# A change to a kernel

A Trainium2 kernel in raw Bass. Each change is traced through the code before it is run; then its result is given, and at the end why.

## The inputs

From the reference program:

~~~python
D_MODEL = 1024
BATCH = 1
SEQ = 512
DEPTH = 1
GRID_W = 64
CTX_LEN = 256
H_RET = 4
RET_DK = 128
RET_DV = 128
RET_W = H_RET * RET_DV
H_GDN = 4
GDN_DK = 128
GDN_DV = 128
GDN_W = H_GDN * GDN_DV
SHORT_CONV = 3
CHUNK = 128
ROPE_BASE = 10000.0
N_STATE = 2 * RET_W + 2 * GDN_W + 4 * H_GDN
N_QUERY = 2 * RET_W + 2 * GDN_W + 2 * D_MODEL
N_IN = N_STATE + N_QUERY
N_EXPERTS = 64
TOP_K = 8
N_GROUPS = 8
TOPK_GROUPS = 4
D_EXPERT = 256
D_SHARED = 256
ROUTED_SCALE = 2.5
EXPERT_BLOCK = 128
EPS = 1e-6
D_MIX = D_MODEL
CONV_CH = D_MIX // 2
CONV_WIDTH = 31
N_HEADS = 8
HEAD_DIM = (D_MIX - CONV_CH) // N_HEADS
ATTN_W = N_HEADS * HEAD_DIM
NA_ROWS = 8
NA_COLS = 16
QB_W = 16
KB_W = 32
N_EXPERTS_2 = 16
D_EXPERT_2 = 2048
EC_FACTOR = 2
N_MOD = 6
NEG_INF = -1e30
W_IN_COLS = 2 * CONV_CH + 3 * ATTN_W
_drawn_inputs = setup_inputs
def setup_inputs(seed=0):
    out = dict(first_inputs(seed))
    for name, value in second_inputs(seed + 1).items():
        if name != "x":
            out[name + "_2"] = value
    return out
def setup_inputs(seed=0):
    import zlib
    import numpy as np
    out = dict(_drawn_inputs(seed))
    spreads = {}
    factors = {'norm_mix_post': 3.65,
     'norm_ffn_post': 5.486,
     'ret_gn_w': 4.362,
     'gdn_norm_w': 4.1,
     'ctx_2': 3.268,
     'b_mod_2': 4.5,
     'norm_mix_g_2': 8.0,
     'conv_b_2': 8.0,
     'conv_ln_g_2': 8.0,
     'conv_ln_b_2': 8.0,
     'rpb_2': 8.0,
     'norm_ffn_g_2': 8.0}
    for name, (base, spread) in spreads.items():
        noise = np.random.default_rng([zlib.crc32(name.encode()), seed]).standard_normal(out[name].shape)
        drawn = base * np.exp(spread * noise) if base else spread * noise
        out[name] = jnp.asarray(drawn.astype(out[name].dtype))
    for name, factor in factors.items():
        out[name] = (out[name] * factor).astype(out[name].dtype)
    return out
~~~

## The kernel

This version passes the check below. Parts that the changes do not touch are left out, as marked.

~~~python
from contextlib import ExitStack
import concourse.bass as bass
import numpy as np
from concourse import mybir
ALU = mybir.AluOpType
ACT = mybir.ActivationFunctionType
F32 = mybir.dt.float32
I32 = mybir.dt.int32
U32 = mybir.dt.uint32
AX = mybir.AxisListType.X
EPS = 1e-6
NX, NC = 4, 2
# ... lines 13 to 54 left out
    cols, at = {}, 0
# ... lines 56 to 64 left out
    def up(self, *step):
        self.n += self.unit
        assert self.total is None or self.n <= self.table[step], (step, self.n)
        if self.total is None:
            self.table[step] = self.n
        return self.sem, self.unit
    def at(self, *step):
        return self.sem, self.table[step] if self.total is not None else 0
    def now(self):
        return self.sem, self.n
# ... lines 75 to 93 left out
        self.arena, self.at, self.hi = arena, lo, hi
# ... lines 95 to 107 left out
class Kernel:
    W = 53100
    def __init__(self, nc, ctx, I, out):
        self.nc, self.I, self.out = nc, I, out
        self.S = Signals(nc, ctx)
        self.arena = ctx.enter_context(nc.sbuf_tensor("arena", [128, self.W], F32))
        self.ps = [ctx.enter_context(nc.psum_tensor(f"b{i}", [128, 512], F32)) for i in range(8)]
        cst = Area(self.arena, 0, self.W)
        self.CT = cst(NCONST)
        self.C = {k: self.CT[:, a:a + n] for k, (a, n) in CCOLS.items()}
        self.ident = self.C["ident"]
        self.C["iota64"] = self.C["iota"][:, 0:64]
        self.X0 = cst.at
        self.X = cst(4096).rearrange("p (t d) -> p t d", t=4)
        self.R0 = cst.at
        self.G1, self.A2, self.S2, self.G2 = cst(1024), cst(1024), cst(1024), cst(1024)
# ... lines 124 to 127 left out
        self.HT = ar(8 * 768).rearrange("p (k n) -> p k n", k=8)
# ... lines 129 to 140 left out
    def tiny(self, n):
        self.small_at += n
        assert self.small_at <= 1024
        return self.small[:, self.small_at - n:self.small_at]
class Norm:
    def __init__(self, K, name, tiles, bufs, trash, ssc, dstT, banks, shared=True):
        self.shared = shared
        self.K, self.name, self.tiles, self.bufs, self.trash = K, name, tiles, bufs, trash
        self.ssc, self.dstT, self.banks = ssc, dstT, banks
        S = K.S
        self.mm, self.dve, self.act, self.pool = S("norm_mm"), S("norm_dve"), S("norm_act"), S("norm_pool")
    def bank(self, i, half):
        return self.K.ps[self.banks[(2 * i + half) % len(self.banks)]]
    def square(self, e, i):
        n, r = self.name, self.ssc[:, i:i + 1]
        e.wait_ge(*self.act.now())
        e.activation(self.trash, self.tiles[i][0], ACT.Square, accum_out=r).then_inc(*self.act.up(n, "sq", i))
        e.wait_ge(*self.act.at(n, "sq", i))
# ... lines 159 to 161 left out
        src, A, _, _ = self.tiles[i]
# ... lines 163 to 168 left out
    def shift(self, e, i):
        n, b = self.name, self.bufs[i % len(self.bufs)]
        e.wait_ge(*self.dve.at(n, "scaled", i))
        e.tensor_tensor(b, b, self.tiles[i][2], ALU.add).then_inc(*(self.pool if self.shared else self.dve).up(n, "row", i))
    def row(self, e, i):
        e.wait_ge(*(self.pool if self.shared else self.dve).at(self.name, "row", i))
    def transpose(self, e, i):
        n, nb, N = self.name, len(self.bufs), len(self.banks)
        self.row(e, i)
        for half in range(2):
            before = 2 * i + half - N
            if before >= 0:
                e.wait_ge(*(self.dve if self.shared and before % 2 else self.act).at(n, *self.last(before % 2), before // 2))
# ... lines 182 to 192 left out
    def out_dve(self, e, i):
        n, col = self.name, self.tiles[i][3]
        e.wait_ge(*self.mm.at(n, i, 1))
        e.tensor_copy(self.dstT[:, 4:8, col:col + 128], heads(self.bank(i, 1)[:, :])).then_inc(*self.dve.up(n, "out", i))
# ... lines 197 to 211 left out
    def shifts(self, e):
        for i in range(len(self.tiles)):
            self.shift(e, i)
# ... lines 215 to 225 left out
        self.K, self.name, self.rows, self.gains, self.banks = K, name, rows, gains, banks
        S = K.S
        self.mm, self.dve, self.act = S("rows_mm"), S("rows_dve"), S("rows_act")
    def spread(self, e, n):
        N = len(self.banks)
        _, j, sel, _, _ = self.rows[n]
# ... lines 232 to 241 left out
        dst, _, _, gain, _ = self.rows[n]
# ... lines 243 to 248 left out
        dst, _, _, gain, plus = self.rows[n]
# ... lines 250 to 261 left out
def first_rows(K):
    S, C, I, ps, msb = K.S, K.C, K.I, K.ps, K.msb
    ar = K.area(K.keep1)
    A1x, S1x, A1c, S1c = ar(1024), ar(1024), ar(1024), ar(1024)
# ... lines 266 to 273 left out
    mm, dve, act_ = S("first_mm"), S("first_dve"), S("first_act")
# ... lines 275 to 279 left out
    K.norm1, K.first_mm = norm, mm
    def sp(e):
# ... lines 282 to 286 left out
        e.dma_start(K.CT, I["consts"]).then_inc(*came_const.up())
        e.dma_start(cx, I["ctx"].rearrange("(t p) d -> p t d", p=128)).then_inc(*came_cx.up("first"))
    def act(e):
# ... lines 290 to 292 left out
        e.dma_start(K.X, I["x"].rearrange("(t p) d -> p t d", p=128)).then_inc(*came_x.up("first"))
# ... lines 294 to 338 left out
def projections(K):
    S, C, I, ps, HT = K.S, K.C, K.I, K.ps, K.HT
    ar = K.area(K.keep1)
    K.FM = FM = ar(12 * 772).rearrange("p (b n) -> p b n", b=12)
    K.RK = RK = ar(3072).rearrange("p (t n) -> p t n", t=6)
    K.RV = RV = ar(3072).rearrange("p (t n) -> p t n", t=6)
    K.RQ = RQ = ar(2048).rearrange("p (t n) -> p t n", t=4)
    GABf = ar(96)
    K.GAB = GABf.rearrange("p (t n) -> p t n", t=6)
    K.keep2 = ar.at
# ... lines 349 to 355 left out
    K.lg, K.alog, K.dtb = lgs[:, 0:8], lgs[:, 8:16], lgs[:, 16:24]
    came_w = [S.dma("win0"), S.dma("win1")]
    came_ab, came_cw, came_lg = S.dma("wab"), S.dma("convw"), S.dma("decays")
    mm, dve, act_, pool_ = S("proj_mm"), S("proj_dve"), S("proj_act"), S("proj_pool")
    K.proj_act, K.proj_dve, K.proj_pool, K.came_lg = act_, dve, pool_, came_lg
    SC = 128.0 ** -0.5
    groups = []
    for ci, (kind, b0) in enumerate((("g", 0), ("v", 4), ("q", 8)), 1):
# ... lines 364 to 387 left out
        for i, (kind, ci, dst, where, _) in enumerate(groups):
# ... lines 389 to 461 left out
    K.wrq, K.came_wrq = wr[0], came_w[0]
    K.rope_k = Rope(K, "k", RK)
    K.rope_q = Rope(K, "q", RQ)
    return pe, dve_, act, pool, sp
class Rope:
    def __init__(self, K, name, M):
        C, S = K.C, K.S
# ... lines 469 to 487 left out
class ModRows:
    def __init__(self, K, mring, mres):
        S, I = K.S, K.I
        self.K, self.mring = K, mring
# ... lines 492 to 497 left out
        self.mm, self.dve = S("modrow_mm"), S("modrow_dve")
# ... lines 499 to 507 left out
        _, bm, _, b, dst = self.blocks[j]
# ... lines 509 to 537 left out
def by_heads(K):
    S, FM, ps = K.S, K.FM, K.ps
    ar = K.area(K.keep2)
    ar(128), ar(36)
    K.KT = KT = ar(3072).rearrange("p (h n) -> p h n", h=4)
    K.QT = QT = ar(2048).rearrange("p (h n) -> p h n", h=4)
    K.KM = KM = ar(3072).rearrange("p (t n) -> p t n", t=6)
    K.VM = VM = ar(3072).rearrange("p (t n) -> p t n", t=6)
    K.keep3 = ar.at
# ... lines 547 to 550 left out
    mm, dve, act_, pool_ = S("heads_mm"), S("heads_dve"), S("heads_act"), S("heads_pool")
    K.heads_mm, K.heads_dve, K.heads_act, K.heads_pool = mm, dve, act_, pool_
# ... lines 553 to 593 left out
    def act(e):
        e.wait_ge(*K.proj_dve.end())
        for i in range(len(groups)):
            if i == N_TM:
                for name, r in (("k", rk), ("q", rq)):
                    e.wait_ge(*dve.at("sum", name))
# ... lines 600 to 604 left out
    def l2(e, name, M, tiles, r):
        n = tiles * 4
        m3 = M.rearrange("p t (h d) -> p (t h) d", h=4)
        e.wait_ge(*pool_.at("sq", name))
        e.tensor_reduce(r, sqs[:, 0:n * 128].rearrange("p (a d) -> p a d", d=128), AX, ALU.add).then_inc(*dve.up("sum", name))
# ... lines 610 to 629 left out
    def pool(e):
        e.wait_ge(*mm.at(N_TM - 1))
        e.wait_ge(*K.proj_act.end())
        for name, M, tiles, last in (("k", KM, 6, 11), ("q", GQ, 4, 15)):
# ... lines 634 to 637 left out
            if name == "q":
                e.wait_ge(*dve.at("sum", "k"))
            e.tensor_tensor(sqs[:, 0:n * 128].rearrange("p (a d) -> p a d", d=128), m3, m3, ALU.mult).then_inc(*pool_.up("sq", name))
# ... lines 641 to 646 left out
def all_of(e, *signals):
    for s in signals:
        e.wait_ge(*s.end())
def retention(K):
    S, C, ps = K.S, K.C, K.ps
# ... lines 652 to 662 left out
    K.keep4 = ar.at
    ra = K.area(K.R0, K.R0 + 4096)
    K.RO = RO = ra(2048).rearrange("p (t n) -> p t n", t=4)
    K.GO = ra(2048).rearrange("p (t n) -> p t n", t=4)
# ... lines 667 to 669 left out
    K.LA = LA = K.tiny(48).rearrange("p (t n) -> p t n", t=6)
    K.BE = BE = K.tiny(48).rearrange("p (t n) -> p t n", t=6)
# ... lines 672 to 674 left out
    mm, dve, act_, pool_ = S("ret_mm"), S("ret_dve"), S("ret_act"), S("ret_pool")
    K.ret = (mm, dve, act_, pool_)
    orders = ((4, 5, 0, 1, 2, 3), (5, 4, 3, 2, 1, 0))
# ... lines 678 to 680 left out
    bank = {g: ps[i % 7] for i, g in enumerate(groups)}
# ... lines 682 to 725 left out
    def act(e):
# ... lines 727 to 736 left out
        for i, g in enumerate(T):
            if i % 2 == 0:
                e.wait_ge(*mm.at(*g))
                dst = (RKT if g[0] == "kt" else RQT)[:, :, g[1] * 128:g[1] * 128 + 128]
                e.activation(dst, heads(bank[g][:, :]), ACT.Copy).then_inc(*act_.up("out", g))
# ... lines 742 to 747 left out
        for t in range(4):
            e.wait_ge(*mm.at("o", t))
            e.activation(RO[:, t, :], bank["o", t][:, :], ACT.Copy).then_inc(*act_.up("o", t))
    def dve_(e):
# ... lines 752 to 755 left out
        e.tensor_tensor(DT, DT, per_col(C["up"], 4), ALU.mult).then_inc(*dve.up("dt", 0))
# ... lines 757 to 759 left out
        for i, g in enumerate(T):
            if i % 2 == 1:
                e.wait_ge(*mm.at(*g))
                dst = (RKT if g[0] == "kt" else RQT)[:, :, g[1] * 128:g[1] * 128 + 128]
                e.tensor_copy(dst, heads(bank[g][:, :])).then_inc(*dve.up("out", g))
# ... lines 765 to 806 left out
        for t in range(4):
# ... lines 808 to 810 left out
            e.tensor_tensor(SCO[t % 2], bank["sc", t][:, :], DT.rearrange("p h n -> p (h n)"), ALU.mult).then_inc(*dve.up("scored", t))
# ... lines 812 to 825 left out
def delta_rule(K):
    S, C, ps = K.S, K.C, K.ps
# ... lines 828 to 839 left out
    mm, dve, act_, pool_ = S("gdn_mm"), S("gdn_dve"), S("gdn_act"), S("gdn_pool")
    K.gdn = (mm, dve, act_, pool_)
    K.modrows = rows
# ... lines 843 to 877 left out
    bank = {x: ps[i % 7] for i, x in enumerate(order)}
    before = {x: order[i - 7] for i, x in enumerate(order) if i >= 7}
# ... lines 880 to 909 left out
    def pe_small(e, n, u):
        s, d, t = units[n]
        B = sets[n % 3]
        X, XT, P, BT = B["XX"][:, 0:256], B["XX"][:, 256:512], B["A"][:, 0:256], B["BT"]
# ... lines 914 to 941 left out
    def pe_large(e, n, u):
        s, d, t = units[n]
        B = sets[n % 3]
# ... lines 945 to 1000 left out
    def act_small(e, n, kind, lv):
        s, d, t = units[n]
        B = sets[n % 3]
# ... lines 1004 to 1012 left out
    def act_large(e, n, ph):
        s, d, t = units[n]
        B = sets[n % 3]
        if ph == 0:
            left(e, n)
            e.wait_ge(*mm.at(n, "G"))
            e.activation(B["EG"], bank[n, "G"][:, :], ACT.Exp).then_inc(*act_.up(n, "EG"))
# ... lines 1020 to 1035 left out
        elif ph == 17 and t < 4 and first[t] == n:
            e.wait_ge(*mm.at(n, "O"))
            e.activation(GO[:, t, :], bank[n, "O"][:, :], ACT.Copy).then_inc(*act_.up(n, "O"))
# ... lines 1039 to 1049 left out
    def dve_small(e, n, ph):
        s, d, t = units[n]
        B = sets[n % 3]
        XX = B["XX"]
# ... lines 1054 to 1062 left out
        elif 4 <= ph < 12 and ph % 2:
            u = ("XX", (ph - 3) // 2)
            e.wait_ge(*mm.at(n, u))
            e.tensor_tensor(XX, XX, bank[n, u][:, :], ALU.subtract).then_inc(*dve.up(n, u))
# ... lines 1067 to 1078 left out
    def dve_large(e, n, ph):
        s, d, t = units[n]
        B = sets[n % 3]
        be = BE[:, t, d * 4:d * 4 + 4]
        endc = 127 if d == 0 else 0
        if ph == 0:
            left(e, n)
            e.wait_ge(*mm.at(n, "g"))
            e.tensor_copy(B["g"], bank[n, "g"][:, 0:4]).then_inc(*dve.up(n, "g"))
# ... lines 1088 to 1103 left out
        elif ph == 3 and t < 4:
            e.wait_ge(*mm.at(n, "Q"))
            e.wait_ge(*pool_.at(n, "ET"))
            e.tensor_tensor(B["ET"], bank[n, "Q"][:, :], B["ET"], ALU.mult).then_inc(*dve.up(n, "Q"))
# ... lines 1108 to 1113 left out
        elif ph == 16:
            e.wait_ge(*mm.at(n, "V"))
            e.tensor_copy(B["vn"], bank[n, "V"][:, :]).then_inc(*dve.up(n, "V"))
        elif ph == 17:
            if t < 4 and first[t] != n:
                e.wait_ge(*mm.at(n, "O"))
                e.wait_ge(*act_.at(first[t], "O"))
                e.tensor_tensor(GO[:, t, :], GO[:, t, :], bank[n, "O"][:, :], ALU.add).then_inc(*dve.up(n, "O"))
# ... lines 1122 to 1125 left out
                    e.tensor_copy(S_[d], p[:, :]).then_inc(*dve.up(n, "S"))
# ... lines 1127 to 1130 left out
                    e.tensor_tensor(S_[d], S_[d], p[:, :], ALU.add).then_inc(*dve.up(n, "S"))
# ... lines 1132 to 1138 left out
    def pool_small(e, n, ph):
        s, d, t = units[n]
        B = sets[n % 3]
# ... lines 1142 to 1157 left out
    def pool_large(e, n, ph):
        s, d, t = units[n]
        B = sets[n % 3]
# ... lines 1161 to 1173 left out
def mixer_out(K):
    S, C, I, ps, HT, X = K.S, K.C, K.I, K.ps, K.HT, K.X
# ... lines 1176 to 1188 left out
    K.KFc = KFc = RYf[:, 0:1024].rearrange("p (b n) -> p b n", b=4)
    K.VTc = VTc = RYf[:, 1024:2048].rearrange("p (t n) -> p t n", t=2)
    K.A1x, K.S1x = GYf[:, 0:1024], GYf[:, 1024:2048]
    cbufs = [GT[:, i, 1024:2048] for i in range(2)]
    K.ss2 = ss2 = K.tiny(20)
    K.H2T = K.area(K.base1)(4096).rearrange("p (k n) -> p k n", k=8)
    r1, r2, r3 = K.tiny(16), K.tiny(16), K.tiny(16)
    K.ssm = ssm = K.tiny(12)
# ... lines 1197 to 1204 left out
    mm, dve, act_, pool_ = S("out_mm"), S("out_dve"), S("out_act"), S("out_pool")
    K.mix = (mm, dve, act_, pool_)
    K.came_rows = came_rows
# ... lines 1208 to 1218 left out
    K.norm2, K.rows_first2 = norm, rows2
    came_cx, came_gain2, K.came_h2 = S.dma("cx2"), S.dma("gains2"), S.dma("h2rows")
# ... lines 1221 to 1225 left out
    bank = {g: ps[i % 8] for i, g in enumerate(groups)}
# ... lines 1227 to 1235 left out
    def sp(e):
        all_of(e, *K.gdn)
        all_of(e, K.modrows.mm, K.modrows.dve)
        e.dma_start(gw2, I["gnw"]).then_inc(*came_gnw.up())
        for n in range(10):
# ... lines 1241 to 1247 left out
            if n == 4:
                e.wait_ge(*dve.at("sums"))
                e.dma_start(X, I["x"].rearrange("(t p) d -> p t d", p=128)).then_inc(*came_x.up("again"))
# ... lines 1251 to 1256 left out
        all_of(e, K.modrows.out)
# ... lines 1258 to 1264 left out
    def pe(e):
        all_of(e, *K.gdn[1:])
        all_of(e, K.modrows.dve)
        for i, g in enumerate(groups):
            if i >= 8:
                evacuated(e, groups[i - 8])
            p = bank[g]
            if g[0] == "gate":
# ... lines 1273 to 1276 left out
                for k in range(8):
                    x = e.matmul(p[:, :], HT[:, k, hs(t)], w[:, k, :], start=(k == 0), stop=(k == 7))
            elif g[0] in ("ryt", "gyt"):
# ... lines 1280 to 1283 left out
                for h in range(4):
                    x = e.transpose(p[:, hs(h)], (RO if g[0] == "ryt" else GO)[:, g[1], hs(h)], K.ident)
# ... lines 1286 to 1296 left out
            else:
                _, t, half = g
                e.wait_ge(*dve.at("merged", t, 1))
                for q in range(4):
                    x = e.transpose(p[:, hs(q)], GT[:, t, hs(half * 4 + q)], K.ident)
# ... lines 1302 to 1364 left out
    def act(e):
        all_of(e, *K.gdn)
        for n in range(6):
            for t in range(4):
                e.wait_ge(*mm.at("gate", n, t))
                dst = (RG, GZ)[n][:, t, :] if n < 2 else GT[:, t, (n - 2) * 512:(n - 1) * 512]
                e.activation(dst, bank["gate", n, t][:, :], ACT.Silu if n < 2 else ACT.Sigmoid).then_inc(*act_.up("gate", n, t))
# ... lines 1372 to 1375 left out
        for kind, dst in (("ryt", RYT), ("gyt", GYT)):
            for t in (0, 2):
                e.wait_ge(*mm.at(kind, t))
                e.activation(dst[:, :, hs(t)], heads(bank[kind, t][:, :]), ACT.Copy).then_inc(*act_.up(kind, t))
        for t in range(4):
            e.wait_ge(*mm.at("mt", t, 0))
            e.activation(MT[:, 0:4, hs(t)], heads(bank["mt", t, 0][:, :]), ACT.Copy).then_inc(*act_.up("mt", t, 0))
# ... lines 1383 to 1387 left out
        for t in range(4):
# ... lines 1389 to 1394 left out
            e.activation(RGf[:, 0:1024], O, ACT.Square, accum_out=ssm[:, t:t + 1]).then_inc(*act_.up("sq", t))
# ... lines 1396 to 1425 left out
    def dve_(e):
        all_of(e, *K.gdn)
# ... lines 1428 to 1433 left out
        e.tensor_tensor(q1, RO3, RO3, ALU.mult).then_inc(*dve.up("sq"))
        e.wait_ge(*dve.now())
        e.tensor_reduce(r2, q1, AX, ALU.add).then_inc(*dve.up("sum"))
        e.wait_ge(*pool_.at("sq"))
# ... lines 1438 to 1449 left out
        for kind, dst in (("ryt", RYT), ("gyt", GYT)):
            for t in (1, 3):
                e.wait_ge(*mm.at(kind, t))
                e.tensor_copy(dst[:, :, hs(t)], heads(bank[kind, t][:, :])).then_inc(*dve.up(kind, t))
        e.wait_ge(*act_.at("gate", 5, 3))
        for t in range(4):
            for c in range(2):
                for kind, at in (("ro", 0), ("go", 1024)):
                    cs = slice(at + c * 512, at + (c + 1) * 512)
                    e.wait_ge(*mm.at(kind, t, c))
                    e.tensor_tensor(GT[:, t, cs], GT[:, t, cs], bank[kind, t, c][:, :], ALU.mult).then_inc(*dve.up(kind, t, c))
                cs = slice(c * 512, (c + 1) * 512)
# ... lines 1462 to 1464 left out
        for t in range(4):
            e.wait_ge(*mm.at("mt", t, 1))
            e.tensor_copy(MT[:, 4:8, hs(t)], heads(bank["mt", t, 1][:, :])).then_inc(*dve.up("mt", t, 1))
# ... lines 1468 to 1472 left out
        for t in range(4):
# ... lines 1474 to 1479 left out
            e.tensor_tensor(X[:, t, :], X[:, t, :], O, ALU.add).then_inc(*dve.up("x", t))
# ... lines 1481 to 1485 left out
            if t == 1:
                norm_c.out_dve(e, 0)
            if t == 2:
                norm_c.out_dve(e, 1)
            if t:
                norm.scale(e, t - 1)
            if t > 1:
                norm.out_dve(e, t - 2)
        norm.scale(e, 3)
        rows2.take_dve(e, 3)
        norm.out_dve(e, 2)
        norm.out_dve(e, 3)
    def pool(e):
        all_of(e, *K.gdn)
        e.tensor_tensor(q2, GO3, GO3, ALU.mult).then_inc(*pool_.up("sq"))
# ... lines 1501 to 1509 left out
        norm_c.shifts(e)
        norm.shifts(e)
# ... lines 1512 to 1518 left out
def experts(K):
    S, C, I, ps = K.S, K.C, K.I, K.ps
# ... lines 1521 to 1526 left out
    for _ in range(3):
        GUB.append(ar(4096).rearrange("p (k n) -> p k n", k=8))
        DNB.append(ar(2048).rearrange("p (k n) -> p k n", k=2))
    K.after_ring = ar.at
    wrt = ar(512).rearrange("p (k n) -> p k n", k=8)
    rbias = ar(64)
    WK = K.tiny(32)
# ... lines 1534 to 1536 left out
    Y = [rows(512) for _ in range(4)]
# ... lines 1538 to 1545 left out
    NR, CAPB, D, G1, G2, H, Z = (ar(64) for _ in range(7))
# ... lines 1547 to 1552 left out
    HS, HST = [Y[0][:, 0:256], Y[0][:, 256:512]], [Y[1][:, 0:256], Y[1][:, 256:512]]
# ... lines 1554 to 1562 left out
    mm, dve, act_, pool_ = S("moe_mm"), S("moe_dve"), S("moe_act"), S("moe_pool")
# ... lines 1564 to 1570 left out
    blocks = [(w, b) for w, r in enumerate(ranks, 1) for b in ((r, 64 + r) if r < RANKS2 else (r,))]
    N = len(blocks)
    last_of = {w: i for i, (w, _) in enumerate(blocks)}
    order = [0, *range(1, blocks[MID][0]), None, *range(blocks[MID][0], 65)]
    number = {w: n for n, w in enumerate(order)}
# ... lines 1576 to 1595 left out
    def sp(e):
# ... lines 1597 to 1602 left out
        all_of(e, K.came_h2, *K.mix)
        e.wait_ge(*dve.at("clear"))
        for i, y in enumerate(rest):
# ... lines 1606 to 1615 left out
        for n, w in enumerate(order):
# ... lines 1617 to 1622 left out
    def pe(e):
# ... lines 1624 to 1666 left out
        for u in range(2):
            for j in range(2):
                x = e.matmul(ps[7][64 * j:64 * j + 64, u * 160:u * 160 + 160], K.ident[:, 64 * u:64 * u + 64], TB, start=True, stop=True, skip_group_check=True)
        x.then_inc(*mm.up("table2"))
        tokens_T(e, 0)
        for i in range(N + 1):
# ... lines 1673 to 1699 left out
            if i < N:
# ... lines 1701 to 1703 left out
                e.transpose(ps[2 + i % 2][:, 0:128], HD[i % 2], K.ident).then_inc(*mm.up("hidT", i))
# ... lines 1705 to 1710 left out
    def shared_hid(e, n):
# ... lines 1712 to 1714 left out
        for j in range(2):
            x = e.transpose(ps[2][:, hs(j)], HS[n % 2][:, hs(j)], K.ident)
# ... lines 1717 to 1730 left out
    def tokens_T(e, i):
# ... lines 1732 to 1738 left out
        for c in range(4):
            x = e.transpose(p[:, hs(c)], XG[i % 6][:, hs(c)], K.ident)
        x.then_inc(*mm.up("xt", i))
    def act(e):
# ... lines 1743 to 1760 left out
        for i in range(N + 1):
# ... lines 1762 to 1768 left out
            if i > 0:
# ... lines 1770 to 1774 left out
                e.activation(Y[q % 4], ps[4 + q % 2][:, :], ACT.Copy, scale=WS[:, b:b + 1]).then_inc(*act_.up("y", q))
# ... lines 1776 to 1784 left out
        up = XGT[n % 2].rearrange("p c n -> p (c n)")[:, 0:256].rearrange("p (j f) -> p j f", j=2)
# ... lines 1786 to 1853 left out
    def place(e):
# ... lines 1855 to 1860 left out
        e.tensor_scalar(G2[0:64, :], NR[0:64, :], nrc, None, ALU.is_gt).then_inc(*dve.up("G2"))
# ... lines 1862 to 1864 left out
        e.tensor_reduce(rcol, G2[0:64, :], AX, ALU.add).then_inc(*dve.up("rcol"))
# ... lines 1866 to 1926 left out
        e.scalar_tensor_tensor(out=GI.bitcast(I32), in0=ps[7][:, 0:160], scalar=C["below"], in1=E0, op0=ALU.add, op1=ALU.add).then_inc(*dve.up("slots"))
    def dve_(e):
        K.norm2.done(e)
        all_of(e, K.mix[0])
# ... lines 1931 to 1956 left out
    def pool(e):
        K.norm2.done(e)
        all_of(e, K.came_h2)
# ... lines 1960 to 1963 left out
        e.wait_ge(*dve.at("PSI"))
        e.tensor_tensor(PSW, PSW, per_row(WK, 32, 64), ALU.mult).then_inc(*pool_.up("PSW"))
        e.wait_ge(*dve.at("slots"))
        all_of(e, *began, zeroed)
        for i in range(6):
            gather(e, i)
        ov_first(e)
        for i in range(N):
            if i == MID - 1:
                ov_pool(e, (i - 1) // 3 * 3)
            gather(e, i + 6)
            e.wait_ge(*act_.at("y", i))
            if i >= 3:
                e.wait_ge(*yout[(i - 3) % 4].at(i - 3))
            b = blocks[i][1]
            e.indirect_dma_start(K.yd[i % 3], off(GI.bitcast(U32)[:, b:b + 1]), Y[i % 4], None, bounds_check=1023,
# ... lines 1980 to 1985 stand in the diff
    gcol, wcol = K.tiny(1), K.tiny(1)
    XG += [later(512), later(512)]
    xr, yb, hd, hdt = later(512), later(512), later(128), later(128)
    xtr = later(512).rearrange("p (c n) -> p c n", c=4)
    b_gu, b_dn, b_t, b_ht = ps[MID % 2], ps[(MID + 1) % 2], ps[6 + (MID + 1) % 2], ps[2 + MID % 2]
    def more(e):
        all_of(e, came_ov)
        return e.value_load(K.ovd[0:1, 0:1], min_val=1, max_val=MORE)
    counts = {}
    def ov_sp(e, k):
        freed(e, k, "gu")
        freed(e, k, "dn")
        if isinstance(e, Count):
            return
        counts["sp"] = n = more(e)
        e.dma_start(K.ovd[64:65, :], K.ovd[0:1, :]).then_inc(o["free"], 16)
# ... lines 2002 to 2014 left out
    def ov_first(e):
        if isinstance(e, Count):
            return
        all_of(e, came_ov)
        ov_slots(e, slice(1, 2), slice(65, 66))
# ... lines 2020 to 2022 left out
        e.indirect_dma_start(xr, None, K.h2d2, off(gcol.bitcast(U32)), bounds_check=1023, oob_is_err=False).then_inc(o["xg"], 16)
    def ov_pool(e, last):
# ... lines 2025 to 2027 left out
        with e.Fori(0, n) as i:
            e.wait_ge(o["yc"], i + 1)
            e.tensor_tensor(pdump, C["below"], C["below"], ALU.add)
# ... lines 2031 to 2035 left out
            e.tensor_tensor(pdump2, C["below"], C["below"], ALU.add).then_inc(o["free"], 16)
            ov_slots(e, bass.ds(i + 2, 1), bass.ds(i + 66, 1))
            e.wait_ge(o["idx"], i * 32 + 64)
            e.tensor_tensor(pdump, C["below"], C["below"], ALU.add)
            e.drain()
            ov_rows(e)
    def ov_pe(e):
        if isinstance(e, Count):
            return
        with e.Fori(0, more(e)) as i:
            e.wait_ge(o["xg"], i * 16 + 16)
            for c in range(4):
                x = e.transpose(b_t[:, hs(c)], xr[:, hs(c)], K.ident)
# ... lines 2049 to 2057 left out
            e.transpose(b_ht[:, 0:128], hd, K.ident).then_inc(o["ht"], 1)
# ... lines 2059 to 2076 left out
    def ov_act(e):
        if isinstance(e, Count):
            return
        with e.Fori(0, more(e)) as i:
            e.wait_ge(o["gu"], i + 1)
            e.activation(hd, b_gu[:, 0:128], ACT.Silu).then_inc(o["si"], 1)
    K.moe = (mm, dve, act_, pool_, *yout)
    return pe, dve_, act, pool, sp
def combine(K):
    S, ps, X = K.S, K.ps, K.X
    at = K.area(K.keep1 + 8192)
    late = K.area(K.keep1 + 28672)
    YA, YB = ([at(1024) for _ in range(4)] for _ in range(2))
    YC = [at(1024), at(1024), at(1024), late(1024)]
    trash, trash2 = late(1024), late(1024)
    tile = [K.yd[i].rearrange("(t p h) d -> t p (h d)", t=4, h=2) for i in range(3)]
# ... lines 2093 to 2100 stand in the diff
            for i, Y in enumerate((YA, YB, YC)):
# ... lines 2102 to 2117 stand in the diff
            if t > 1:
                norm_x.out_act(e, t - 2)
        square(e, 3)
        norm_x.out_act(e, 2)
        norm_x.out_act(e, 3)
    def square(e, t):
# ... lines 2124 to 2137 stand in the diff
        e.reciprocal(r, r).then_inc(*dve.up("rms", t))
        e.wait_ge(*dve.now())
        e.scalar_tensor_tensor(out=X[:, t, :], in0=YB[t], scalar=r, in1=X[:, t, :], op0=ALU.mult, op1=ALU.add).then_inc(*dve.up("x", t))
    def dve_(e):
        begin(e)
        for t in range(4):
# ... lines 2144 to 2158 stand in the diff
    ar = K.area(K.keep1 + 2048)
    fm = lambda n: ar(4 * n).rearrange("p (b n) -> p b n", b=4)
    K.QF, K.KF = QF, KF = fm(512), fm(512)
    K.VT = VT = ar(2048).rearrange("p (t n) -> p t n", t=4)
    K.VC, K.CY, K.YCT, K.YAT = VC, CY, YCT, YAT = fm(542), fm(512), fm(512), fm(512)
    K.RPB = [ar(896).rearrange("p (m n) -> p m n", m=14) for _ in range(2)]
    cw = fm(32)
    K.lnr = lnr = ar(1024)
    gain = ar(1024)
    K.keep5 = ar.at
    wr = [ar(4096), ar(4096), K.area(K.keep1 + 12504)(4096)]
    came_cw, K.came_ln, came_gain = S.dma("convw2"), S.dma("lnr"), S.dma("gains2")
    came_w = [S.dma("win2_0"), S.dma("win2_1"), S.dma("win2_2")]
    mm, dve, act_, pool_ = S("proj2_mm"), S("proj2_dve"), S("proj2_act"), S("proj2_pool")
    K.proj2 = (mm, dve, act_, pool_)
    norm = K.norm3
    K.rows_b2 = rows = Rows(K, "block2b", [(K.G1, 2, "selx", None, 0.0), (K.S2, 3, "selx", None, 0.0), (K.G2, 5, "selx", None, 0.0),
# ... lines 2176 to 2181 left out
    number = {g: i for i, g in enumerate(order)}
# ... lines 2183 to 2195 left out
    def pe(e):
        for i, (kind, ci, where) in enumerate(groups):
# ... lines 2198 to 2216 left out
            for k in range(8):
                if kind == "v":
                    x = e.matmul(p[:, :], HT[:, k, hs(where)], w[:, k, :], start=(k == 0), stop=(k == 7))
                else:
                    x = e.matmul(p[:, :], w[:, k, hs(where)], HT[:, k, 0:512], start=(k == 0), stop=(k == 7))
            x.then_inc(*mm.up(i))
    def act(e):
        norm.done(e)
        for i, (kind, _, where) in enumerate(groups):
# ... lines 2226 to 2268 left out
def attention(K):
    S, C, I, ps = K.S, K.C, K.I, K.ps
# ... lines 2271 to 2273 left out
    HTf = K.HT.rearrange("p k n -> p (k n)")
# ... lines 2275 to 2277 left out
    mx, mx2 = K.tiny(64), K.tiny(64)
    m4, v4 = K.tiny(4), K.tiny(4)
    wo_area = K.area(K.keep5 + 3072)
    K.wo = wo = [wo_area(4096).rearrange("p (k n) -> p k n", k=8) for _ in range(2)]
    K.YM = YM = K.VC.rearrange("p b n -> p (b n)")[:, 0:2048].rearrange("p (t n) -> p t n", t=4)
    CY4 = CY.rearrange("p b n -> p (b n)").rearrange("p (t n) -> p t n", t=4)
    came_r = [S.dma(f"rpb{i}") for i in range(4)]
    K.came_wo = came_wo = [S.dma("wo2_0"), S.dma("wo2_1")]
    mm, dve, act_, pool_ = S("att_mm"), S("att_dve"), S("att_act"), S("att_pool")
    K.att = (mm, dve, act_, pool_)
    PARTS = (((0, 0, 4),), ((0, 4, 2), (1, 0, 2)), ((1, 2, 4),))
    on_dve = lambda part, n: part == 0 or (part == 2 and n % 2 == 1)
    def sp(e):
        all_of(e, *K.proj2)
# ... lines 2292 to 2301 left out
    def pool(e):
        all_of(e, *K.proj2)
        valid(e, 0)
        for n in range(20):
# ... lines 2306 to 2310 left out
            if n == 3:
                e.wait_ge(*pool_.at("centred"))
                e.tensor_tensor(CY4, YM, YM, ALU.mult).then_inc(*pool_.up("sq"))
# ... lines 2314 to 2327 left out
    def pe(e):
        all_of(e, *K.proj2)
        for n in range(20):
# ... lines 2331 to 2336 left out
            if n == 0:
                for t in range(4):
                    if t >= 2:
                        e.wait_ge(*act_.at("ym", t - 2))
                    for b in range(4):
                        x = e.transpose(ps[6 + t % 2][:, hs(b)], CY[:, b, hs(t)], K.ident)
                    x.then_inc(*mm.up("ym", t))
    def scores(e, n):
        c, t = n // 4, n % 4
        lo, hi = slice(0, 64), slice(64, 128)
# ... lines 2347 to 2354 left out
    def spread(e, n):
# ... lines 2356 to 2358 left out
        for part in range(3):
            for k in range(4):
                j = part * 4 + k
                x = e.transpose(ps[3 + part][:, hs(k)], SB[n % 2][:, j // 6, hs(j % 6)], K.ident)
            x.then_inc(*mm.up("spread", n, part))
# ... lines 2364 to 2377 left out
    def pt(e, n, part, sig):
# ... lines 2379 to 2381 left out
        e.wait_ge(*mm.at("spread", n, part))
        for i, k, m in PARTS[part]:
            p = ps[3 + part]
# ... lines 2385 to 2387 left out
            if sig is dve:
                e.tensor_copy(d, s).then_inc(*dve.up("pt", n, part))
            else:
                e.activation(d, s, ACT.Copy).then_inc(*act_.up("pt", n, part))
    def act(e):
        all_of(e, *K.proj2)
        for n in range(20):
            if n < 16:
# ... lines 2396 to 2400 left out
                for i in range(2):
                    j = 2 * n + i
                    e.activation(SB[n % 2][:, i, :], SB[n % 2][:, i, :], ACT.Exp, bias=mx[:, j:j + 1],
                                 accum_out=mx2[:, j:j + 1]).then_inc(*act_.up("exp", n, i))
            if 1 <= n <= 16:
                for part in range(3):
                    if not on_dve(part, n - 1):
                        pt(e, n - 1, part, act_)
# ... lines 2409 to 2422 left out
    def dve_(e):
        all_of(e, *K.proj2)
        for n in range(20):
# ... lines 2426 to 2442 left out
            if 1 <= n <= 16:
                for part in range(3):
                    if on_dve(part, n - 1):
                        pt(e, n - 1, part, dve)
# ... lines 2447 to 2453 left out
            if n == 0:
                e.wait_ge(*act_.at("ym", 3))
                e.tensor_reduce(m4, YM, AX, ALU.add).then_inc(*dve.up("sum"))
            if n == 1:
                e.wait_ge(*dve.at("sum"))
                e.tensor_scalar(m4, m4, -1.0 / 512, None, ALU.mult).then_inc(*dve.up("mean"))
            if n == 4:
                e.wait_ge(*pool_.at("sq"))
# ... lines 2462 to 2466 left out
def mixer_out2(K):
    S, ps, X = K.S, K.ps, K.X
# ... lines 2469 to 2481 left out
    K.norm_f = norm = Norm(K, "ffn2", [(X[:, t, :], K.A2, K.S2, t * 128) for t in range(4)], K.H2, lsc[:, 1024:2048],
                           K.ss2[:, 8:12], H2T, range(4))
    groups = [("yct", t) for t in range(4)] + [("o", t, c) for t in range(4) for c in range(2)]
    def bank(g):
        return g[1] if g[0] == "yct" else 5 + (2 * g[1] + g[2]) % 3
    def pe(e):
        all_of(e, *K.att)
        for i, g in enumerate(groups):
            p = ps[bank(g)]
            if i >= 7:
                e.wait_ge(*dve.at(*groups[i - 3]))
            if g[0] == "yct":
                for h in range(4):
                    x = e.transpose(p[:, hs(h)], YM[:, g[1], hs(h)], K.ident)
# ... lines 2496 to 2522 left out
    def act(e):
        all_of(e, *K.att)
# ... lines 2525 to 2533 left out
    def dve_(e):
        all_of(e, *K.att)
# ... lines 2536 to 2539 left out
        for g in groups[4:]:
            _, t, c = g
            cs = slice(c * 512, (c + 1) * 512)
            e.wait_ge(*mm.at(*g))
            e.tensor_tensor(otmp[c], ps[bank(g)][:, :], K.G1[:, cs], ALU.mult).then_inc(*dve.up(*g))
            e.wait_ge(*dve.now())
            e.tensor_tensor(X[:, t, cs], X[:, t, cs], otmp[c], ALU.add).then_inc(*dve.up("x", t, c))
            if c:
                norm.scale(e, t)
                if t:
                    norm.out_dve(e, t - 1)
        norm.out_dve(e, 3)
    def pool(e):
        all_of(e, *K.att)
        norm.shifts(e)
# ... lines 2555 to 2557 left out
def experts2(K):
    S, C, I, ps, X = K.S, K.C, K.I, K.ps, K.X
# ... lines 2560 to 2578 left out
    NR = len(slots)
    m4, v4 = K.tiny(4), K.tiny(4)
    spare = [K.tiny(1), K.tiny(1)]
    AE = SIL[0:16, 0, :]
    ss2 = K.ss2
# ... lines 2584 to 2598 left out
    at = {u: i for i, u in enumerate(pieces)}
# ... lines 2600 to 2604 left out
    back_to.update({g: ps[free_banks[i % 7]] for i, g in enumerate(late)})
    reused = {g: late[i - 7] for i, g in enumerate(late) if i >= 7}
    def opened(e):
        all_of(e, *K.mix2)
        K.rows_b2.done(e)
    def sp(e):
        all_of(e, *K.att)
        e.dma_start(K.wrt2, I["w_rt_2"].rearrange("p k n -> p (k n)")).then_inc(*K.came_wr2.up())
        for i, (kind, n, q, *part) in enumerate(pieces):
# ... lines 2614 to 2617 left out
            if i == 4:
# ... lines 2619 to 2621 left out
                all_of(e, kept)
# ... lines 2623 to 2629 left out
            cs = slice(part[0] * 2048, part[0] * 2048 + 2048) if part else slice(0, 4096)
            e.dma_start(slots[i % NR][:, cs], source[kind][n, q][:, cs]).then_inc(*came[i % NR].up("w", i))
        for t in range(4):
            e.wait_ge(*dve.at("final", t))
            e.dma_start(K.out[0, t * 128:(t + 1) * 128, :], X[:, t, :]).then_inc(*sent.up(t))
# ... lines 2635 to 2641 left out
    def pe(e):
        opened(e)
        e.wait_ge(*dve.at("aff"))
        for t in range(4):
            x = e.transpose(ps[5][0:16, hs(t)], AF[:, t, :], K.ident)
        x.then_inc(*mm.up("affT"))
        e.wait_ge(*dve.at("indices"))
        eye = K.ident[0:16, 0:16].rearrange("p (q o) -> p o q", o=2)
        for o in range(2):
            r = slice(64 * o, 64 * o + 64)
            e.matmul(ps[6][r, 0:16], IXf, K.ident[0:16, 0:16], start=True, stop=True, skip_group_check=True)
            e.matmul(ps[6][r, 16:32], TOPV, K.ident[0:16, 0:16], start=True, stop=True, skip_group_check=True)
# ... lines 2654 to 2657 left out
        for n in range(17):
# ... lines 2659 to 2664 left out
            if n < 16:
                for c in range(2):
# ... lines 2667 to 2671 left out
                    for j in range(4):
                        x = e.transpose(ps[5][:, hs(j)], HID[:, c, hs(j)], K.ident)
# ... lines 2674 to 2680 left out
    def tokens_T(e, q):
        e.wait_ge(*came_xg[q % 2].at(q))
        for half in range(2):
            if q:
                e.wait_ge(*dve.at("add", 2 * q - 2, 3, half))
            for j in range(4):
                x = e.transpose(ps[6 + half][:, hs(j)], XG[q % 2][:, hs(half * 4 + j)], K.ident)
# ... lines 2688 to 2718 left out
    def back(e, n):
        e.wait_ge(*dve.at("st", n))
        e.wait_ge(*dve.at("y", n))
        for t in range(4):
            for hf in range(2):
# ... lines 2724 to 2737 left out
                r = slice(64 * hf, 64 * hf + 64)
                e.matmul(back_to[n, t, hf][:, :], ST[n % 2][r, hs(t)], Y2[n % 2][r, :], start=True, stop=True).then_inc(*mm.up("back", n, t, hf))
    def act(e):
# ... lines 2741 to 2755 left out
        for t in range(4):
            r = ss2[:, 12 + t:13 + t]
            e.wait_ge(*dve.at("add", 15, t, 1))
            e.activation(XG[t % 2], X[:, t, :], ACT.Square, accum_out=r).then_inc(*act_.up("sq", t))
# ... lines 2760 to 2771 left out
    def dve_(e):
# ... lines 2773 to 2801 left out
        for n in range(17):
# ... lines 2803 to 2814 left out
            if n > 0:
                q = n - 1
                for t in range(4):
                    for hf in range(2):
                        o = X[:, t, hf * 512:(hf + 1) * 512]
# ... lines 2820 to 2844 left out
    def final(e, t):
        r = ss2[:, 12 + t:13 + t]
# ... lines 2847 to 2850 left out
        e.scalar_tensor_tensor(out=X[:, t, :], in0=X[:, t, :], scalar=r, in1=gfin, op0=ALU.mult, op1=ALU.mult).then_inc(*dve.up("final", t))
    def pool(e):
        opened(e)
        e.wait_ge(*norm.pool.at("ffn2", "row", 3))
        for o in range(2):
            r = slice(64 * o, 64 * o + 64)
            e.tensor_copy(G2h[r, :], K.G2[r, o * 512:(o + 1) * 512]).then_inc(*pool_.up("g2h", o))
            e.wait_ge(*pool_.now())
        all_of(e, kept)
# ... lines 2860 to 2896 left out
def layouts(i):
    f = lambda k: np.asarray(i[k])
    A = {"consts": CONSTS}
# ... lines 2900 to 2974 left out
~~~

## The check

Each version is built for the chip and then run in the instruction-level simulator with its race detector on. The run must end, and the outputs must be finite and agree with the reference within bounds. A version can fail by a data race, a semaphore race, a deadlock, NaN or inf, wrong values, a read of memory that it has not written, or a refusal by the build. The simulator fills memory that was never written with NaN and refuses most reads of bytes that still belong to an earlier tile.

## Change 1, to the kernel above

~~~diff
--- before.py
+++ after.py
@@ -1980,6 +1980,7 @@
                                  oob_is_err=False, compute_op=ALU.add).then_inc(*yout[i % 4].up(i))
         if not isinstance(e, Count):
             e.wait_ge(o["xg"], counts["pool"] * 16 + 16)
+            e.tensor_tensor(pdump, C["below"], C["below"], ALU.add)
     o = {n: S("o_" + n).sem for n in ("idx", "w", "xg", "xt", "xc", "gu", "si", "hm", "ht", "hc", "dn", "yc", "yw", "free", "end")}
     came_ov = S.dma("ovn")
     pdump, pdump2 = K.tiny(1), K.tiny(1)
@@ -2093,8 +2094,9 @@
     ss2 = K.ss2
     came_y = [S.dma(f"ring{i}") for i in range(12)]
     dve, act_ = S("comb_dve"), S("comb_act")
-    norm_x = Norm(K, "mix2x", [(X[:, t, :], K.A1x, K.S1x, t * 128) for t in range(4)], YA, trash2, ss2[:, 0:4], K.HT, range(4, 8))
+    norm_x = Norm(K, "mix2x", [(X[:, t, :], K.A1x, K.S1x, t * 128) for t in range(4)], YA, trash2, ss2[:, 0:4], K.HT, range(4, 8), shared=False)
     K.norm3, K.comb = norm_x, dve
+    mm, halves, squares = S("comb_mm"), (slice(0, 512), slice(512, 1024)), K.tiny(8)
     def sp(e):
         all_of(e, *K.moe)
         for t in range(4):
@@ -2102,16 +2104,31 @@
                 e.dma_start(Y[t], tile[i][t]).then_inc(*came_y[3 * t + i].up("y", t))
     def begin(e):
         e.wait_ge(*came_y[0].at("y", 0))
+    def bank(t, h):
+        return ps[2 * (t % 2) + h]
     def pe(e):
-        begin(e)
+        all_of(e, *K.moe[1:3])
+        for _ in range(10):
+            e.matmul(ps[7][:, :], K.ident, K.CT[:, 0:512], start=True, stop=True)
+        for t in range(4):
+            if t >= 2:
+                e.wait_ge(*dve.at("gained", t - 2, 1))
+                e.wait_ge(*act_.at("sq", t - 2, 1))
+            for i, Y in enumerate((YA, YB, YC)):
+                e.wait_ge(*came_y[3 * t + i].at("y", t))
+                for h in range(2):
+                    x = e.matmul(bank(t, h)[:, :], K.ident, Y[t][:, halves[h]], start=(i == 0), stop=(i == 2))
+            x.then_inc(*mm.up("sum", t))
     def act(e):
         begin(e)
         for t in range(4):
             r = ss2[:, 16 + t:17 + t]
-            e.wait_ge(*dve.at("sum", t))
-            e.wait_ge(*act_.now())
-            e.activation(trash, YA[t], ACT.Square, accum_out=r).then_inc(*act_.up("sq", t))
-            e.wait_ge(*act_.now())
+            e.wait_ge(*mm.at("sum", t))
+            for h in range(2):
+                e.wait_ge(*act_.now())
+                e.activation(trash[:, halves[h]], bank(t, h)[:, :], ACT.Square,
+                             accum_out=squares[:, 2 * t + h:2 * t + h + 1]).then_inc(*act_.up("sq", t, h))
+            e.wait_ge(*dve.at("squares", t))
             e.activation(r, r, ACT.Sqrt, bias=K.eps, scale=1.0 / 1024).then_inc(*act_.up("rms", t))
             if t:
                 square(e, t - 1)
@@ -2124,14 +2141,11 @@
         e.wait_ge(*dve.at("x", t))
         norm_x.square(e, t)
     def total(e, t):
-        e.wait_ge(*came_y[3 * t].at("y", t))
-        e.wait_ge(*came_y[3 * t + 1].at("y", t))
-        e.tensor_tensor(YA[t], YA[t], YB[t], ALU.add).then_inc(*dve.up("part", t))
-        e.wait_ge(*dve.now())
-        e.wait_ge(*came_y[3 * t + 2].at("y", t))
-        e.tensor_tensor(YA[t], YA[t], YC[t], ALU.add).then_inc(*dve.up("sum", t))
-        e.wait_ge(*dve.now())
-        e.tensor_tensor(YB[t], YA[t], K.G2, ALU.mult).then_inc(*dve.up("gained", t))
+        e.wait_ge(*mm.at("sum", t))
+        for h in range(2):
+            e.tensor_tensor(YB[t][:, halves[h]], bank(t, h)[:, :], K.G2[:, halves[h]], ALU.mult).then_inc(*dve.up("gained", t, h))
+        e.wait_ge(*act_.at("sq", t, 1))
+        e.tensor_tensor(ss2[:, 16 + t:17 + t], squares[:, 2 * t:2 * t + 1], squares[:, 2 * t + 1:2 * t + 2], ALU.add).then_inc(*dve.up("squares", t))
     def residual(e, t):
         r = ss2[:, 16 + t:17 + t]
         e.wait_ge(*act_.at("rms", t))
@@ -2144,15 +2158,12 @@
             total(e, t)
             if t:
                 norm_x.scale(e, t - 1)
+                norm_x.shift(e, t - 1)
             residual(e, t)
-            if t > 1:
-                norm_x.out_dve(e, t - 2)
         norm_x.scale(e, 3)
-        norm_x.out_dve(e, 2)
-        norm_x.out_dve(e, 3)
+        norm_x.shift(e, 3)
     def pool(e):
         begin(e)
-        norm_x.shifts(e)
     return pe, dve_, act, pool, sp
 def projections2(K):
     S, I, ps, HT = K.S, K.I, K.ps, K.HT
~~~

### Trace

1. Hunks in order.
 - Hunk 1: one more Pool `tensor_tensor` on `pdump`, after the `o["xg"]` wait.
 - Hunk 2: `norm_x` gets `shared=False`. New names are `mm` (`comb_mm`), `halves` and `squares = K.tiny(8)`.
 - Hunk 3: PE makes ten writes to `ps[7]`, then sums YA, YB and YC through `K.ident` into `ps[2*(t%2)+h]`, banks 0 to 3. ACT squares those banks by halves.
 - Hunk 4: `total` multiplies the banks by G2 into YB and adds the two partial squares into `ss2[:, 16+t]`.
 - Hunk 5: the shifts move from Pool to DVE, and the `out_dve` calls and `norm_x.shifts` go.

2. Hunk 1. Are the operands real and legal? `C["below"]` is used as a scalar column elsewhere, and `pdump` is `K.tiny(1)`, both SBUF. The closure reads `pdump` when the engine function runs, after its assignment. The same instruction already stands in `ov_pool`. It writes only a dump cell on the Pool engine, and in `ov_pool` an `e.drain()` follows each write of it. No reader of `pdump` is printed. Closed.

3. Names and shapes. `came_y` has 12 entries. `came_y[3*t+i].at("y", t)` matches the sp line `up("y", t)`, so t=0 uses 0,1,2 and t=3 uses 9,10,11. Each matmul has a [128,128] stationary, a [128,512] moving operand and one 2 KiB bank as output. `squares` columns 2t and 2t+1 reach 7, within 8. `ss2` has 20 columns and 16+t reaches 19. The `tiny` total against 1024 cannot be formed from the printed lines, and growth is 8 floats.

4. Warm-up on `ps[7]`. Can an expert-stage reader still be in that bank? PE waits `all_of(e, *K.moe[1:3])`, which is dve and act of the experts, the engines that evacuate PSUM. Pool cannot read PSUM. The overflow loop's banks also belong to this stage, and it is entered in the middle of the blocks (`MID`), before the last `y` signals. The operands `K.ident` and `K.CT[:, 0:512]` are the loaded constants; `NCONST` is not printed, but the table holds at least a 128-wide identity and other masks. The garbage in `ps[7]` is overwritten by `norm_x`'s tile 1, half 1 transpose (banks 4..7, index 3), later on the same PE queue.

5. Accumulation, t=0. Order: YA h0 start into bank 0, YA h1 start into bank 1, YB to both, YC to both with stop. The two open groups are in different banks, so by the Trainium skill's PSUM page neither `first_mm` clears the other's bits. The last matmul carries `mm.up("sum", 0)`, and matmuls complete in program order, so that one increment covers bank 0 as well. The value is fp32 YA+YB+YC, as the removed adds gave.

6. Bank reuse. t=2 returns to banks 0 and 1. PE waits `dve.at("gained", 0, 1)` and `act_.at("sq", 0, 1)`; counts are cumulative, so both halves have been read by both engines. t=3 waits for t=1's likewise, on banks 2 and 3.

7. Do the SBUF overwrites clear PE's reads? `total(t)` writes YB[t] after `mm.at("sum", t)`, so PE has finished reading YB[t]. `norm_x.scale` writes YA[t-1] on DVE after `total(t-1)` has made the same wait. YC is only read.

8. DVE dependencies. YB[t] written by "gained" is read in `residual` after the `reciprocal` and `e.wait_ge(*dve.now())`; that count includes both gained increments. The add of `squares` waits for `act_.at("sq", t, 1)`, which covers half 0 too. The ACT Sqrt waits `dve.at("squares", t)`. The two halves of `trash` are separated by `act_.now()`.

9. ACT and DVE on one bank. Both start on `mm.at("sum", t)` alone: ACT reads `bank(t, 0)` for Square while DVE may read `bank(t, 0)` for the G2 product. The PSUM page says that two different engines on the same bank and quadrant collide on silicon, reads against reads included. No line orders these two. As memory accesses they are both reads, so no value depends on their order. Whether the simulator counts a read beside a read as a conflict, no printed line decides. This remains the one open exposure.

10. Deadlock, traced at t=1. DVE `total(1)` needs sum 1 and sq(1,1). ACT reaches sq(1) after rms(0), which needs squares(0); there is no loop. ACT then does rms(1) after squares(1), and `square(0)` after x(0). DVE `scale(0)` waits for that square, then `shift(0)` waits its own "scaled", then `residual(1)` needs rms(1), already issued before `square(0)`.
 At t=2 ACT's `out_act(0)` needs PE's transpose of tile 0. The old combine `pe` held only `begin`, so the transposes come later on PE, after sum 3. Sum 3 needs gained(1,1) and sq(1,1), both before this point in their queues, and DMAs that wait only on `K.moe`. ACT t=2 needs sum 2, which needs t=0's readers. No cycle. Transposes of tile 2 wait for `out_act(0)` by `before = 0`, and that is free by then.

11. `shared=False`. `shift` increments `self.dve` and `row` waits on `self.dve` under "row", both conditional on the same flag. `transpose` takes `self.act` for both halves' evacuation when not shared, so `out_act` must copy both; its body is left out. The flag has its own branches in the class, in keeping with the dropped `out_dve`. DVE calls `shift` for 0, 1, 2 in the loop and 3 at the end, matching four rows. `experts2` waits on `norm.pool.at("ffn2", "row", 3)`, which is a shared norm and unaffected.

12. Later users of banks 0 to 3 and of the aliased areas. `projections2` follows on PE after sum 3, while ACT and DVE may still read banks 2 and 3. Its banks and waits are left out. Its groups over `HT[:, k, 0:512]` need all four tiles out, and tile 3's `out_act` follows sq(3) on ACT; x(3), which ACT waits for before square 3, follows gained(3). Only an early `spread` or "v" group could slip ahead, and that cannot be decided here. For the area loads, `K.comb` still is the DVE signal, and x(t) follows sum(t), so it covers PE's reads of YC too.

13. Weighing. No certain fault turned up: sums, reuse waits, counts and the engine cycle all close. The riskiest new access is PE overwriting banks 0 and 1 at t=2, closed by the "gained" and "sq" waits at t-2. Left are the unordered ACT and DVE reads of one bank, a hazard on silicon that may or may not be reported in the simulator, and the unseen bank choice in `projections2`. Both would be B. The forecast is that the version passes.

Verdict before the run: it passes the check (chance of passing: 66 in 100).

### Result

The version failed with a data race.

~~~text
PsumBankConflict: PSUM bank conflict (core 0): Activation READ(b0) and the earlier DVE READ(b0) both use PSUM bank 0, partitions 0-31, and nothing orders them: the earlier instruction is DVE instruction #915 and engine Activation is only synchronized with DVE instructions through #914.
Prior Instruction I-13111 : DVE TensorTensor wait:S[comb_mm]>=1 out=[dt.float32@arena_set+32329:[[53100, 128], [1, 512]]] in=[dt.float32@b0_set:[[512, 128], [1, 512]], dt.float32@arena_set+10313:[[53100, 128], [1, 512]]] op=AluOpType.mult  update:S[comb_dve]++1
Current Instruction I-16169 : ACT Activation wait:S[comb_act]>=0 out=[dt.float32@arena_set+49737:[[53100, 128], [1, 512]], dt.float32@arena_set+13396:[[53100, 128], [1, 1]]] in=[dt.float32@b0_set:[[512, 128], [1, 512]], 0, 1, 0] func=ActivationFunctionType.Square  update:S[comb_act]++1
~~~

## Trying a fix

Step 9 found this fault. Activation's Square and DVE #915, the "gained" product, both read bank 0 after `comb_mm` reaches 1, and Activation knows DVE only through #914. A repair has to order the two reads per half; `total` serves, because it waits for "sq" afterwards anyway.

~~~diff
--- before.py
+++ after.py
@@ -2144,6 +2144,6 @@
         e.wait_ge(*mm.at("sum", t))
         for h in range(2):
+            e.wait_ge(*act_.at("sq", t, h))
             e.tensor_tensor(YB[t][:, halves[h]], bank(t, h)[:, :], K.G2[:, halves[h]], ALU.mult).then_inc(*dve.up("gained", t, h))
-        e.wait_ge(*act_.at("sq", t, 1))
         e.tensor_tensor(ss2[:, 16 + t:17 + t], squares[:, 2 * t:2 * t + 1], squares[:, 2 * t + 1:2 * t + 2], ALU.add).then_inc(*dve.up("squares", t))
     def residual(e, t):
~~~

Each DVE product now starts after ACT has finished with that half's bank, for all four tiles. The wait on "sq", t, 1 still precedes the `squares` add. ACT's squares need only `comb_mm` and earlier ACT work, so the earlier wait adds no cycle, and no count changes. The remaining risk is a left-out PE write in `projections2` to banks 2 and 3 before tile 3 has been read, which the first fault may have hidden. Chance of passing: 77 in 100.

The patched version passed the check.

The run confirms that ordering the two reads per half clears the conflict and that no second fault shows in the check; the patched version was not run on a chip. The patch cures the fault. It gives up DVE starting on "sum" alone, though product 0 may still overlap square 1. `act` could carry the order instead, with a wait on "gained", t, h before each Square. The forecast's `projections2` risk was a guess at left-out lines.

## Why change 1 failed

By the PSUM page of the Trainium skill, two different engines that access one bank and 32-partition quadrant at the same time collide, reads against reads included. The wait on the matmul puts each reader after the matmul but does not order the two readers against each other. Before the change the sum lay in SBUF: ACT squared `YA[t]` and DVE multiplied it there, where the rule does not apply. A run on a chip can go wrong when the reads overlap: the page measured `PSUM_COLLISION` and wrong data for ScalarE-read with VectorE-read. This kernel on a chip: not run.

The trace in hindsight. Step 9 found the exact pair and cited the rule on reads against reads. It then discounted it because "they are both reads, so no value depends on their order". That contradicts the page it had just used, which reports colliding readers getting wrong data.

Its doubt whether the checker counts two reads was also avoidable. The rule makes no exception for reads, so an unordered pair had to be counted as a likely failure. The report needs no rare timing, since no wait orders the pair at any t.

Step 13 then called "No certain fault" and forecast a pass, although the missing order was certain. Step 8 checked the `sq` and `squares` waits, but as guards of the SBUF partial sums; the wait on `sq` stood after both products and so did not guard the bank reads before it. The open groups of step 5 and the reuse waits of step 6 hold, and the patched version keeps both.

To carry over. When a change lets two of TensorE, ScalarE and VectorE use one PSUM bank and quadrant, look for waits that order the two accesses, even where both are reads. When ScalarE and VectorE both consume a matmul's output, a shared wait on the matmul does not order them against each other.
